# A change to a kernel

A Trainium2 kernel in Tile for eight cores. Each change is traced through the code before it is run; then its result is given, and at the end why.

## The inputs

From the reference program:

~~~python
D_MODEL = 1024
BATCH = 1
SEQ = 2048
DEPTH = 1
CHUNK = 64
D_MIX = D_MODEL
HEAD_DIM = 64
NORM_EPS = 1e-6
RWKV_WIDTH = D_MIX // 2
RWKV_HEADS = RWKV_WIDTH // HEAD_DIM
DECAY_LORA = 32
ICLR_LORA = 32
GATE_LORA = 96
RWKV_COLS = 3 * RWKV_WIDTH + DECAY_LORA + ICLR_LORA + GATE_LORA
GN_EPS = 64e-5
ATT_WIDTH = D_MIX - RWKV_WIDTH
ATT_Q_HEADS = ATT_WIDTH // HEAD_DIM
ATT_KV_HEADS = 2
ATT_GROUP = ATT_Q_HEADS // ATT_KV_HEADS
WINDOW = 128
WINDOW_CHUNKS = WINDOW // CHUNK
KEY_BAND = WINDOW_CHUNKS * CHUNK
ATT_COLS = (ATT_Q_HEADS + 2 * ATT_KV_HEADS) * HEAD_DIM
IN_COLS = RWKV_COLS + ATT_COLS
REL_BUCKETS = 32
REL_MAX_DIST = 128
NEG_INF = -1e30
N_GROUPS = 4
EXPERTS_PER_GROUP = 8
N_EXPERTS = N_GROUPS * EXPERTS_PER_GROUP
TOP_K = 2
D_EXPERT = D_MODEL // 2
ROW_BLOCK = 128
kernel_name = "hybrid_rwkv7_swa_sink_hmoe_block"
~~~

The reference program's inputs, by name, type and shape, before any split over the cores:

~~~text
x: bfloat16 [1, 2048, 1024]
c: bfloat16 [1, 1024]
ada_w: bfloat16 [1, 1024, 6144]
ada_b: bfloat16 [1, 6144]
norm1_g: bfloat16 [1, 1024]
w_in: bfloat16 [1, 1024, 2464]
rwkv_shift_mix: bfloat16 [1, 1696]
rwkv_w0: bfloat16 [1, 512]
rwkv_w2: bfloat16 [1, 32, 512]
rwkv_a0: bfloat16 [1, 512]
rwkv_a2: bfloat16 [1, 32, 512]
rwkv_g2: bfloat16 [1, 96, 512]
rwkv_k_k: bfloat16 [1, 512]
rwkv_k_a: bfloat16 [1, 512]
rwkv_r_k: bfloat16 [1, 8, 64]
rwkv_ln_w: bfloat16 [1, 512]
rwkv_ln_b: bfloat16 [1, 512]
q_norm_g: bfloat16 [1, 64]
k_norm_g: bfloat16 [1, 64]
attn_sinks: bfloat16 [1, 8]
rel_bias: bfloat16 [32, 8]
w_out: bfloat16 [1, 1024, 1024]
norm2_g: bfloat16 [1, 1024]
router_grp_w: bfloat16 [1, 1024, 4]
router_grp_b: bfloat16 [1, 4]
router_exp_w: bfloat16 [1, 1024, 32]
router_exp_b: bfloat16 [1, 32]
exp_w1: bfloat16 [1, 32, 1024, 512]
exp_w3: bfloat16 [1, 32, 1024, 512]
exp_w2: bfloat16 [1, 32, 512, 1024]
~~~

## The kernel

This version passes the check below. Parts that the changes do not touch are left out, as marked.

~~~python
import numpy as np
import ml_dtypes
import concourse.bass as bass
from concourse import mybir
from concourse.kernels.custom_comms.mesh import (
    tile_mesh_allgather_device,
    tile_mesh_alltoall_device,
)
F32, BF, I32, U32 = mybir.dt.float32, mybir.dt.bfloat16, mybir.dt.int32, mybir.dt.uint32
AF = mybir.ActivationFunctionType
OP = mybir.AluOpType
AX = mybir.AxisListType
GROUPS = [list(range(8))]
DBG = False
STOP = 99
LN20 = float(np.log(2.0**20))
C0 = float(0.5 * np.exp(-0.5))
NBLK = 39
NUNC = 16
NEG = -1e30
def input_shard_spec():
    ax = ("core_a", "core_b", "hbm")
    return {"ada_w": (None, None, ax), "ada_b": (None, ax)}
def _bucket(rel):
    half, exact = 16, 8
    b = np.where(rel > 0, half, 0)
    n = np.abs(rel)
    nf = np.maximum(n, 1).astype(np.float32)
    import math
    large = exact + (np.log(nf / np.float32(exact)) / np.float32(math.log(128 / exact)) * np.float32(half - exact)).astype(np.int32)
    large = np.minimum(large, half - 1)
    return b + np.where(n < exact, n, large)
def _consts():
    s = np.arange(128)[:, None]
    t = np.arange(128)[None, :]
    same = (s // 64) == (t // 64)
    strict = (same & (s < t)).astype(np.float32)
    incl = (same & (s <= t)).astype(np.float32)
# ... lines 39 to 47 left out
    iota = np.tile(np.arange(128)[None], (128, 1))
# ... lines 49 to 56 left out
def kernel(tc, ins, outs):
    nc = tc.nc
    PE, V, S, G = nc.tensor, nc.vector, nc.scalar, nc.gpsimd
    out = outs[0]
    pid = nc.partition_id()
    def T(pool, shape, dt, name, **kw):
        return pool.tile(list(shape), dt, name=name, tag=kw.pop("tag", name), **kw)
    def dump(name, ap, shape, dt):
        if DBG:
            d = nc.dram_tensor("dbg_" + name, list(shape), dt)
            nc.sync.dma_start(d[:], ap)
    cbf_np, cf_np, oh_np, flag_np = _consts()
    cbf_d = nc.inline_tensor(cbf_np, name="c_bf")
# ... lines 70 to 72 left out
    evc = [0]
    def evac(o, i):
        evc[0] += 1
        if evc[0] % 2:
            V.tensor_copy(o, i)
        else:
            S.copy(o, i)
    def mm(o, l, r, start, stop, **kw):
        PE.matmul(o, lhsT=l, rhs=r, start=start, stop=stop, **kw)
    from contextlib import ExitStack
    with ExitStack() as st:
        per = st.enter_context(tc.tile_pool(name="per", bufs=1))
        ap_ = st.enter_context(tc.tile_pool(name="ap", bufs=2, space=bass.MemoryType.PSUM))
        yps = [None]
        pps = [tc.alloc_tile_pool(name="pp", bufs=6, space=bass.MemoryType.PSUM)]
        def PS(name, dt=F32, alt=False, yb=False):
            if yb:
                return yps[0].tile([128, 512], dt, name=name, tag="yb")
            return (ap_ if alt else pps[0]).tile([128, 512 if dt == F32 else 1024], dt, name=name, tag="alt" if alt else "mm")
# ... lines 92 to 94 left out
        dumpc = T(per, [128, 1], F32, "dumpc")
        idb = cbf[:, 0:128]
        mask4 = cbf[:, 128:640]
        lvl = [cbf[:, 640 + 128 * i: 768 + 128 * i] for i in range(6)]
# ... lines 99 to 104 left out
        x_own = T(per, [128, 2, 1024], BF, "x_own")
        gt2r = T(per, [128, 1024], F32, "gt2r")
        wr = T(per, [128, 8, 36], BF, "wr")
        modT = T(per, [128, 48], F32, "modT")
# ... lines 109 to 111 left out
        tmp_pool = st.enter_context(tc.tile_pool(name="tmp", bufs=2))
        mix = tc.alloc_tile_pool(name="mix", bufs=1)
        stB = tc.alloc_tile_pool(name="stB", bufs=1, side="right")
        wkP = tc.alloc_tile_pool(name="wkP", bufs=1)
        stQ = tc.alloc_tile_pool(name="stQ", bufs=1)
        st1 = tc.alloc_tile_pool(name="st1", bufs=1)
# ... lines 118 to 123 left out
        flagc = T(stB, [128, 1], F32, "flagc")
        nc.sync.dma_start(prow0[0:8], ins["c"][0].rearrange("(k p) -> k p", p=128))
        S.dma_start(prow0[8:14], ins["ada_b"][0].rearrange("(k p) -> k p", p=128))
        nc.sync.dma_start(cbf[:], cbf_d[:])
        nc.sync.dma_start(x_own[:], xrow[bass.ds(pid * 256, 256), :].rearrange("(j p) d -> p j d", p=128))
        nc.sync.dma_start(x_h[:], xrow[bass.ds((pid * 256 + 1984) % 2048, 64), :])
        S.dma_start(prow0[14:22], ins["norm1_g"][0].rearrange("(k p) -> k p", p=128))
        S.dma_start(prow0[22:30], ins["norm2_g"][0].rearrange("(k p) -> k p", p=128))
        nc.sync.dma_start(ada[:, 0:4], adav[:, 0:4])
        nc.sync.dma_start(ada[:, 4:8], adav[:, 4:8])
        G.dma_start(cf[:], cf_d[:])
        G.dma_start(flagc[:], flag_d[bass.ds(pid, 1), :].rearrange("o p -> p o"))
        mhalf = T(per, [128, 3], F32, "mhalf")
        G.memset(mhalf[:], -0.5)
# ... lines 138 to 141 left out
        o = 12
        for n_, c_ in [("rwkv_w0", 4), ("rwkv_a0", 4), ("rwkv_k_k", 4), ("rwkv_k_a", 4)]:
            G.dma_start(prow1[o:o + c_], ins[n_][0].rearrange("(k p) -> k p", p=128))
            o += c_
        wv = ins["w_in"][0].rearrange("(k p) n -> p k n", p=128)
        for c_ in ((1024, 1696), (512, 1024)):
            nc.sync.dma_start(w_in[:, :, c_[0]:c_[1]], wv[:, :, c_[0]:c_[1]])
        W2A = T(stB, [64, 4, 2, 128], BF, "W2A")
        V.memset(W2A[:], 0.0)
        nc.sync.dma_start(W2A[0:32, :, 0, :], ins["rwkv_w2"][0].rearrange("l (i n) -> l i n", i=4))
        nc.sync.dma_start(W2A[32:64, :, 1, :], ins["rwkv_a2"][0].rearrange("l (i n) -> l i n", i=4))
        g2 = T(stB, [96, 512], BF, "g2")
        nc.sync.dma_start(g2[:], ins["rwkv_g2"][0])
        p0 = PS("p0", BF)
        PE.transpose(p0[:, 0:30], prow0[:], idb[0:30, 0:30])
        pc0 = T(stB, [128, 30], F32, "pc0")
        V.tensor_copy(pc0[:], p0[:, 0:30])
        sc_t = T(st1, [128, 8], F32, "sc_t")
        S.activation(sc_t[:], pc0[:, 0:8], AF.Tanh, scale=0.5)
        V.tensor_scalar(sc_t[:], sc_t[:], 0.5, 0.5, OP.mult, OP.add)
        V.tensor_mul(sc_t[:], sc_t[:], pc0[:, 0:8])
# ... lines 163 to 172 left out
        V.tensor_add(mloc[:], pav[:, :, 1], mloc[:])
        tile_mesh_allgather_device(tc, modT[:].rearrange("p (r f) -> p r f", r=8), mloc[:],
                                   "R p f -> S p R f", replica_groups=GROUPS)
        V.tensor_copy(w_in[:, 0, bass.ds(0, 2, step=1696)], modT[:, 0:2])
        for c_ in ((0, 512), (1696, 2464)):
            nc.sync.dma_start(w_in[:, :, c_[0]:c_[1]], wv[:, :, c_[0]:c_[1]])
        lnw = T(mix, [128, 512], BF, "lnw")
        lnb = T(mix, [128, 512], BF, "lnb")
# ... lines 181 to 183 left out
        rb = T(per, [128, 36], BF, "rb")
        nc.sync.dma_start(lnw[:], ins["rwkv_ln_w"][0:1].broadcast_to([128, 512]))
        nc.sync.dma_start(lnb[:], ins["rwkv_ln_b"][0:1].broadcast_to([128, 512]))
        nc.sync.dma_start(relb[:], ins["rel_bias"][:])
        nc.sync.dma_start(oh[:], oh_d[:])
        for hh in range(2):
            nc.sync.dma_start(sinkc[hh * 64:hh * 64 + 64, :],
                        ins["attn_sinks"][0].rearrange("(i a) -> a i", a=2)[hh:hh + 1].broadcast_to([64, 4]),
                        allow_slow_non_contiguous=True)
        nc.sync.dma_start(wr[:, :, 0:4], ins["router_grp_w"][0].rearrange("(k p) n -> p k n", p=128))
        nc.sync.dma_start(wr[:, :, 4:36], ins["router_exp_w"][0].rearrange("(k p) n -> p k n", p=128))
        nc.sync.dma_start(rb[:, 0:4], ins["router_grp_b"][0:1].broadcast_to([128, 4]))
        nc.sync.dma_start(rb[:, 4:36], ins["router_exp_b"][0:1].broadcast_to([128, 32]))
        zt = T(wkP, [128, 512], BF, "zt")
        G.memset(zt[:], 0.0)
        V.tensor_scalar(zt[:, 0:1], w_in[:, 7, 2463:2464], 0.0, None, OP.mult)
        dense = nc.dram_tensor("dense", [2176 * 1024], BF)
        dense_rows = dense[:].rearrange("(r d) -> r d", d=1024)
        nc.sync.dma_start(dense[:].rearrange("(p t d) -> p t d", p=128, d=512), zt[:].unsqueeze(1).broadcast_to([128, 34, 512]))
        ss = T(st1, [128, 3], F32, "ss")
        V.memset(ss[:], 1024.0)
# ... lines 205 to 229 left out
        for k in range(8):
            px = PS("px")
            sl = slice(k * 128, (k + 1) * 128)
            for q in range(2):
                mm(px[:, 0:64], x_h[:, sl], dg[0:64, 2, q, 0:64], q == 0, q == 1)
# ... lines 235 to 241 left out
        for k in range(8):
            V.tensor_scalar(hT[:, k, 0:64], xT[:, k, 0:64], G1f[:, k:k + 1], sh1f[:, k:k + 1], OP.mult, OP.add)
            if k % 2:
                V.tensor_scalar(hT[:, k, 64:320], xT[:, k, 64:320], G1[:, k:k + 1], modT[:, k:k + 1], OP.mult, OP.add)
            else:
                S.activation(hT[:, k, 64:320], xT[:, k, 64:320], AF.Identity, bias=modT[:, k:k + 1], scale=G1[:, k:k + 1])
        st1.release()
        st1 = tc.alloc_tile_pool(name="st1b", bufs=1, reuse_waits="tile")
        hTl = T(stB, [128, 8, 320], BF, "hTl")
# ... lines 251 to 256 left out
        p1 = PS("p1", BF)
        PE.transpose(p1[:, 0:64], prow1[:], idb[0:64, 0:64])
        pc = T(mix, [128, 36], F32, "pc")
        V.tensor_copy(pc[:], p1[:, 0:36])
# ... lines 261 to 273 left out
        V.memset(mh1[:], -0.5)
        def project(cols, tok, name):
            ps = PS(name)
            m = cols.stop - cols.start
            n = tok.stop - tok.start
            for k in range(8):
                mm(ps[0:m, 0:n], w_in[:, k, cols], hT[:, k, tok], k == 0, k == 7)
            return ps
        def shift(ps, m, col, o):
            t_ = tmp_pool.tile([128, 256], F32, name="sh", tag="sh")
            S.activation(t_[0:m], ps[0:m, 0:256], AF.Copy, scale=pc[0:m, col:col + 1])
            V.scalar_tensor_tensor(o, ps[0:m, 1:257], pomm[0:m, col:col + 1], t_[0:m], OP.mult, OP.add)
        lo = T(stB, [64, 256], BF, "lo")
        lof = T(stB, [64, 256], BF, "lof")
        ps = project(slice(1536, 1600), slice(63, 320), "plo")
# ... lines 289 to 292 left out
        ps = project(slice(1600, 1696), slice(63, 320), "pgl")
# ... lines 294 to 346 left out
        AR = T(wkP, [128, 4, 2, 2, 128], BF, "AR")
# ... lines 348 to 383 left out
        AKV = T(wkP, [128, 2, 8, 2, 64], BF, "AKV")
        Bk = T(wkP, [128, 2, 8, 64], BF, "Bk")
        Kk = T(wkP, [128, 2, 8, 64], BF, "Kk")
        Vt = T(wkP, [128, 2, 8, 64], BF, "Vt")
        def ttok(src, dst):
            ps = PS("ptt", BF)
            for j in range(2):
                for i in range(4):
                    PE.transpose(ps[:, (j * 4 + i) * 128:(j * 4 + i + 1) * 128], src(i, j), idb)
            pv = ps[:].rearrange("p (j h n) -> p j h n", j=2, h=8)
            for j in range(2):
                evac(dst(j), pv[:, j])
# ... lines 396 to 400 left out
        wk = tc.alloc_tile_pool(name="wk", bufs=1, reuse_waits="tile")
        X = T(wk, [128, 16, 4, 128], BF, "X")
# ... lines 403 to 420 left out
        TT = T(wk, [128, 16, 128], BF, "TT")
        P1 = T(wk, [128, 16, 128], BF, "P1")
        def b4(ap):
            return ap.unsqueeze(1).broadcast_to([128, 4, 128])
        for q in range(4):
# ... lines 426 to 432 left out
        for l in range(1, 6):
            bb = 2 ** l
            def half(ap, w):
                return ap.rearrange("p u (k w b) -> p (u k) w b", w=2, b=bb)[:, :, w, :]
            for q in range(4):
# ... lines 438 to 458 left out
        yp = tc.alloc_tile_pool(name="yp", bufs=1, space=bass.MemoryType.PSUM, reuse_waits="tile")
        pps[0] = tc.alloc_tile_pool(name="pp2", bufs=4, space=bass.MemoryType.PSUM, reuse_waits="tile")
        ps = PS("ptt", BF)
# ... lines 462 to 473 left out
        WU = T(wkP, [128, 2, 8, 2, 64], BF, "WU")
# ... lines 475 to 485 left out
        NM = T(mix, [128, 4, 4, 64], BF, "NM")
# ... lines 487 to 547 left out
        ps = PS("pva", alt=True)
# ... lines 549 to 554 left out
        for i2 in range(2):
            pn = PS("pnq", alt=True)
            mm(pn[:], bones, qsq[:, 2 * i2:2 * i2 + 2].rearrange("p a t -> p (a t)"), True, True)
            S.activation(qi[:, 2 * i2:2 * i2 + 2].rearrange("p a t -> p (a t)"), pn[:], AF.Ln, scale=1.0 / 64, bias=eps6[:])
        for g in range(2):
            pn = PS("pnk", alt=True)
            mm(pn[:, 0:320], bones, ksq[:, g], True, True)
            S.activation(ki[:, g], pn[:, 0:320], AF.Ln, scale=1.0 / 64, bias=eps6[:])
        S.activation(qi[:], qi[:], AF.Exp, scale=-0.5)
        S.activation(ki[:], ki[:], AF.Exp, scale=-0.5)
        qbd = T(stQ, [128, 16, 2, 64], F32, "qbd")
        G.memset(qbd[:], 0.0)
        khat = T(stQ, [128, 2, 320], F32, "khat")
        for hh in range(2):
            r_ = slice(hh * 64, hh * 64 + 64)
            G.tensor_tensor(qbd[r_, :, hh, :], qf[r_].rearrange("p i (c t) -> p (i c) t", c=4),
                            qi[r_].rearrange("p i (c t) -> p (i c) t", c=4), OP.mult)
        G.tensor_tensor(khat[:], kaf[:], ki[:], OP.mult)
        scr = nc.dram_tensor("relscr", [4, 128 * 191], BF)
        bsb = T(stQ, [128, 4, 191], BF, "bsb")
        for i in range(4):
# ... lines 576 to 579 left out
            evac(bsb[:, i], pr[:, 0:191])
        nc.sync.dma_start(scr[:].rearrange("i (p n) -> p i n", n=191), bsb[:])
        biast = T(stQ, [128, 2, 4, 128], BF, "biast")
        for hh in range(2):
            o_ = hh * 64 * 191 + 63
            nc.sync.dma_start(biast[hh * 64:hh * 64 + 64, 1],
                              scr[:, o_:o_ + 190 * 64].rearrange("i (q w) -> q i w", w=190)[:, :, 0:128])
        negm = T(mix, [128, 1], F32, "negm")
        V.tensor_scalar(negm[:], flagc[:], 1.0, -NEG, OP.subtract, OP.mult)
        V.tensor_copy(biast[:, 0], biast[:, 1])
        V.tensor_scalar(biast[:, 0, :, 0:64], biast[:, 1, :, 0:64], negm[:], None, OP.add)
        stB.release()
        p2 = tc.alloc_tile_pool(name="p2", bufs=1, side="right", reuse_waits="tile")
        at = tc.alloc_tile_pool(name="at", bufs=4, side="right", reuse_waits="tile")
        allm = T(p2, [128, 9, 768], BF, "allm")
        G.memset(allm[:, 0], 0.0)
        tile_mesh_allgather_device(tc, allm[:, 1:9], mine[:].rearrange("p i n -> p (i n)"),
                                   "R p f -> S p R f", replica_groups=GROUPS)
        yb = [yp.tile([128, 2, 4, 64], F32, name="yb%d" % p_, tag="yb%d" % p_) for p_ in range(2)]
        first = [True, True]
# ... lines 600 to 607 left out
        for j in range(2):
            ps = PS("prq")
            for h in range(8):
                i, p_ = h // 2, slice((h % 2) * 64, (h % 2) * 64 + 64)
                mm(ps[p_, i * 128:(i + 1) * 128], WU[:, j, h, 0], X[:, j * 8 + h, 1], True, True)
            V.tensor_add(RqT[:, :, j], ps[:].rearrange("p (i t) -> p i t", i=4), AR[:, :, j, 1])
# ... lines 614 to 640 left out
        for c in range(4):
# ... lines 642 to 645 left out
            lg = T(at, [128, 4, 128], F32, "lg")
            V.tensor_add(lg[:], ps[:].rearrange("p (i k) -> p i k", i=4), biast[:, 0 if c == 0 else 1])
            mx = T(at, [128, 4], F32, "mx")
            V.tensor_reduce(mx[:], lg[:], AX.X, OP.max)
# ... lines 650 to 656 left out
        for c in range(4):
# ... lines 658 to 665 left out
            for i in range(4):
                PE.transpose(pt[:, i * 128:(i + 1) * 128], pr_[:, i], idb)
            prT = T(at, [128, 4, 128], BF, "prT")
            S.copy(prT[:], pt[:, 0:512].rearrange("p (i q) -> p i q", i=4))
            po = PS("po", alt=True)
            for i in range(4):
                for hh in range(2):
                    mm(po[hh * 64:hh * 64 + 64, i * 64:(i + 1) * 64], Vb[:, c, (i // 2) * 64:(i // 2) * 64 + 64],
                       prT[:, i, hh * 64:hh * 64 + 64], True, True)
            S.copy(yT[:, 4:8, c * 64:(c + 1) * 64], po[:, 0:256].rearrange("p (i t) -> p i t", i=4))
        at.release()
        wk.release()
        stQ.release()
        wkP.release()
        w13p = tc.alloc_tile_pool(name="w13p", bufs=1, side="right", reuse_waits="tile")
        lt = tc.alloc_tile_pool(name="lt", bufs=1, reuse_waits="tile")
        w_out = T(lt, [128, 8, 1024], BF, "w_out")
        nc.sync.dma_start(w_out[:], ins["w_out"][0].rearrange("(k p) n -> p k n", p=128))
        w13 = T(w13p, [128, 8, 8, 2, 256], BF, "w13")
        V.tensor_copy(w13[:, :, 0, :, 0:1], allm[:, 8, 64:80].rearrange("p (m w) -> p m w", w=2).unsqueeze(3))
        pr4 = pid // 2
        hcol = (pid % 2) * 256
        for mh in range(2):
            for w_, nm in enumerate(("exp_w1", "exp_w3")):
                src = ins[nm][0].rearrange("(m f) d n -> f m d n", f=4)[bass.ds(pr4, 1), mh * 4:mh * 4 + 4, :, bass.ds(hcol, 256)]
                for m_ in range(4):
                    nc.sync.dma_start(w13[:, mh * 4 + m_, :, w_, :], src[:, m_].rearrange("o (k p) n -> p (o k) n", p=128))
        def rowb(dst, col):
            for h_ in range(2):
                pr = PS("prow")
                for k in range(4):
                    kk_ = h_ * 4 + k
                    PE.matmul(pr[:, k * 128:(k + 1) * 128], lhsT=col[:, kk_:kk_ + 1].broadcast_to([128, 128]),
                              rhs=idf, start=True, stop=True)
                evac(dst[:, h_ * 512:(h_ + 1) * 512], pr[:])
        gt1r = T(lt, [128, 1024], F32, "gt1r")
        G2r = T(lt, [128, 1024], F32, "G2r")
        sh2r = T(lt, [128, 1024], F32, "sh2r")
        x1 = T(p2, [128, 2, 1024], F32, "x1")
        rowb(gt1r, modT[:, 16:24])
        rowb(G2r, G2c)
        rowb(sh2r, modT[:, 24:32])
        rowb(gt2r, modT[:, 40:48])
        wrf = T(lt, [128, 8, 36], F32, "wrf")
        V.tensor_copy(wrf[:], wr[:])
# ... lines 711 to 716 left out
        for c in range(4):
            j, t_ = c // 2, slice((c % 2) * 64, (c % 2) * 64 + 64)
            for h in range(8):
                par, i = h % 2, h // 2
                p_ = slice(par * 64, par * 64 + 64)
                mm(yb[par][t_, j, i], RqT[p_, i, j, t_], Sl[p_, c, i * 64:(i + 1) * 64], False, True, skip_group_check=True)
        yc = T(lt, [128, 2, 4, 2, 64], F32, "yc")
# ... lines 724 to 744 left out
        for j in range(2):
            for i in range(4):
                PE.transpose(pt[:, (i * 2 + j) * 128:(i * 2 + j + 1) * 128], ytok[:, j, i * 128:(i + 1) * 128], idb)
        evac(yT[:, 0:4], pt[:].rearrange("p (i t) -> p i t", i=4))
        dump("yT", yT[:], [128, 8, 256], BF)
        for j in range(2):
            for n in range(2):
                ps = PS("pop")
                ns = slice(n * 512, (n + 1) * 512)
                for kx, k in enumerate((4, 5, 6, 7, 0, 1, 2, 3)):
                    mm(ps[:], yT[:, k, j * 128:(j + 1) * 128], w_out[:, k, ns], kx == 0, kx == 7)
                V.tensor_tensor(x1[:, j, ns], ps[:], gt1r[:, ns], OP.mult)
                G.tensor_tensor(x1[:, j, ns], x1[:, j, ns], x_own[:, j, ns], OP.add)
        dump("x1", x1[:], [128, 2, 1024], F32)
        x1T = T(lt, [128, 8, 256], F32, "x1T")
        for k in range(8):
            ps = PS("px1")
            for j in range(2):
                PE.transpose(ps[:, j * 128:(j + 1) * 128], x1[:, j, k * 128:(k + 1) * 128], idf)
            evac(x1T[:, k], ps[:, 0:256])
        ss2 = T(lt, [128, 2], F32, "ss2")
        rs2 = T(lt, [128, 2], F32, "rs2")
        junk2 = T(lt, [128, 1024], BF, "junk2", tag="ytok")
        for j in range(2):
            S.activation(junk2[:], x1[:, j], AF.Square, accum_out=ss2[:, j:j + 1])
        V.tensor_scalar(ss2[:], ss2[:], 1.0 / 1024, 1e-6, OP.mult, OP.add)
        G.tensor_tensor(rs2[:], ss2[:], mhalf[:, 0:2], OP.pow)
        h2b = T(p2, [128, 2, 1024], BF, "h2b")
        for j in range(2):
            xs = T(lt, [128, 1024], F32, "xs%d" % j)
            V.scalar_tensor_tensor(xs[:], x1[:, j], rs2[:, j:j + 1], G2r[:], OP.mult, OP.mult)
            (G if j else V).tensor_tensor(h2b[:, j], xs[:], sh2r[:], OP.add)
        lgt = T(lt, [128, 2, 40], F32, "lgt")
        V.memset(lgt[:], -3e38)
        ps = PS("prt")
        for j in range(2):
            for k in range(8):
                PE.matmul(ps[:, j * 36:(j + 1) * 36], lhsT=x1T[:, k, j * 128:(j + 1) * 128], rhs=wrg[:, k],
                          start=(k == 0), stop=(k == 7))
        Gt = T(p2, [128, 2, 32], F32, "Gt")
        for j in range(2):
            V.scalar_tensor_tensor(lgt[:, j, 0:4], ps[:, j * 36:j * 36 + 4], rs2[:, j:j + 1], rcst[:, 0:4], OP.mult, OP.add)
# ... lines 787 to 802 left out
        V.tensor_copy(gif[:], gi8[:, :, 0])
        V.tensor_tensor(goh[:], gif[:].unsqueeze(2).broadcast_to([128, 2, 4]),
                        iota[:, 0:4].unsqueeze(1).broadcast_to([128, 2, 4]), OP.is_equal)
        V.tensor_scalar(goh[:], goh[:], 1.0, -NEG, OP.subtract, OP.mult)
        for j in range(2):
            V.tensor_tensor(lgt[:, j, 8:40].rearrange("p (g e) -> p g e", g=4), lgt[:, j, 8:40].rearrange("p (g e) -> p g e", g=4),
                            goh[:, j].unsqueeze(2).broadcast_to([128, 4, 8]), OP.add)
            V.max(e8[:, j], lgt[:, j, 8:40])
            V.max_index(ei8[:, j], e8[:, j], lgt[:, j, 8:40])
        V.tensor_copy(eif[:], ei8[:, :, 0:2])
        V.tensor_tensor(ge_[:], lgt[:, :, 0:4], g8[:, :, 0:1].broadcast_to([128, 2, 4]), OP.subtract)
        S.activation(ge_[:], ge_[:], AF.Exp)
        V.tensor_reduce(gs[:], ge_[:], AX.X, OP.add)
        V.reciprocal(gs[:], gs[:])
        V.tensor_sub(ed[:], e8[:, :, 1], e8[:, :, 0])
        S.activation(ed[:], ed[:], AF.Exp)
        V.tensor_scalar(ww[:, :, 0], ed[:], 1.0, None, OP.add)
        V.reciprocal(ww[:, :, 0], ww[:, :, 0])
        V.tensor_mul(ww[:, :, 0], ww[:, :, 0], gs[:])
        V.tensor_mul(ww[:, :, 1], ww[:, :, 0], ed[:])
        for j in range(2):
            V.tensor_scalar(Gt[:, j], iota[:, 0:32], eif[:, j, 0:1], ww[:, j, 0:1], OP.is_equal, OP.mult)
            V.tensor_scalar(oh2[:, j], iota[:, 0:32], eif[:, j, 1:2], ww[:, j, 1:2], OP.is_equal, OP.mult)
            V.tensor_add(Gt[:, j], Gt[:, j], oh2[:, j])
        V.scalar_tensor_tensor(h2b[:, 0, 0:1], Gt[:, 0, 0:1], 0.0, h2b[:, 0, 0:1], OP.mult, OP.add)
        dump("Gt", Gt[:], [128, 2, 32], F32)
        dump("h2b", h2b[:], [128, 2, 1024], BF)
        gall = T(p2, [128, 16, 32], F32, "gall")
        tile_mesh_allgather_device(tc, gall[:].rearrange("p (r j) e -> p r (j e)", r=8),
                                   Gt[:].rearrange("p j e -> p (j e)"), "R p f -> S p R f", replica_groups=GROUPS, stream="gate")
        h2d = nc.dram_tensor("h2d", [128, 16 * 1024], BF)
        h2d_rows = h2d[:].rearrange("p (t d) -> (p t) d", t=16)
        tile_mesh_allgather_device(tc, h2d[:].rearrange("p (r f) -> p r f", r=8),
                                   h2b[:].rearrange("p j d -> p (j d)"), "R p f -> S p R f", replica_groups=GROUPS)
        lt.release()
        mix.release()
        w2p = tc.alloc_tile_pool(name="w2p", bufs=1, side="right", reuse_waits="tile")
        w2s = T(w2p, [128, 8, 2, 1024], BF, "w2s")
        src = ins["exp_w2"][0].rearrange("(m f) d n -> f m d n", f=4)[bass.ds(pr4, 1), :, bass.ds(hcol, 256), :]
        for m_ in range(8):
            nc.sync.dma_start(w2s[:, m_], src[:, m_].rearrange("o (k p) n -> p (o k) n", p=128))
        mo = tc.alloc_tile_pool(name="mo", bufs=1, reuse_waits="tile")
        cmask = T(mo, [128, 8, 16], F32, "cmask")
        G.memset(cmask[:], 1.0)
        G.memset(cmask[:, :, 0:1], 0.0)
        thr = T(mo, [128, 16], F32, "thr")
        V.tensor_scalar(thr[:], iota[:, 0:16], 128.0, None, OP.mult)
        gsel = T(mo, [128, 16, 8], F32, "gsel")
        V.tensor_copy(gsel[:], gall[:, :, bass.ds(pidv // 2, 8, step=4)])
        hm = T(mo, [128, 16, 8], BF, "hm")
        V.tensor_scalar(hm[:], gsel[:], 0.0, None, OP.is_gt)
        psx = PS("pcnt")
        hmf = hm[:].rearrange("p t m -> p (t m)")
        mm(psx[:, 128:256], aones, hmf, True, True)
        mm(psx[:, 0:128], triu, hmf, True, True)
        tot = T(mo, [128, 8, 16], F32, "tot")
        cum = T(mo, [128, 8, 16], F32, "cum")
        V.tensor_copy(tot[:], psx[:, 128:256].rearrange("p (t m) -> p m t", m=8))
        V.tensor_tensor_scan(cum[:].rearrange("p m t -> p (m t)"), cmask[:].rearrange("p m t -> p (m t)"),
                             tot[:].rearrange("p m t -> p (m t)"), 0.0, OP.mult, OP.add)
        cmp_ = T(mo, [128, 8, 16], F32, "cmp_")
# ... lines 864 to 875 left out
        V.tensor_tensor(cum[:], cum[:], base[:].unsqueeze(2).broadcast_to([128, 8, 16]), OP.add)
        slot = T(mo, [128, 16, 8], F32, "slot")
        V.tensor_tensor(slot[:], psx[:, 0:128].rearrange("p (t m) -> p t m", m=8), cum[:].rearrange("p m t -> p t m"), OP.add)
        V.tensor_mul(slot[:], slot[:], hm[:])
        sl1 = T(mo, [128, 16, 2], F32, "sl1")
        V.tensor_reduce(sl1[:], slot[:].rearrange("p t (g s) -> p t s g", s=2), AX.X, OP.add)
        sli = T(mo, [128, 32], I32, "sli")
        bli = T(mo, [128, 32], I32, "bli")
        blk = T(mo, [128, 32], F32, "blk")
        pos = T(mo, [128, 32], F32, "pos")
        V.tensor_copy(sli[:], sl1[:].rearrange("p t s -> p (t s)"))
        V.tensor_single_scalar(bli[:], sli[:], 7, OP.logical_shift_right)
        V.tensor_copy(blk[:], bli[:])
        V.scalar_tensor_tensor(pos[:], blk[:], -128.0, sl1[:].rearrange("p t s -> p (t s)"), OP.mult, OP.add)
        vals = T(mo, [128, 16, 2, 4], BF, "vals")
        hit = T(mo, [128, 16, 2], F32, "hit")
        wgt = T(mo, [128, 16, 2], F32, "wgt")
        V.tensor_reduce(hit[:], hm[:].rearrange("p t (g s) -> p t s g", s=2), AX.X, OP.max)
        V.tensor_reduce(wgt[:], gsel[:].rearrange("p t (g s) -> p t s g", s=2), AX.X, OP.add)
        V.tensor_copy(vals[:, :, :, 2], wgt[:])
        V.tensor_sub(vals[:, :, :, 3], wgt[:], vals[:, :, :, 2])
        V.tensor_scalar(vals[:, :, :, 0], hit[:], cf[:, 320:321], None, OP.mult)
        V.tensor_add(vals[:, :, :, 0], vals[:, :, :, 0], hit[:])
        V.tensor_mul(vals[:, :, :, 1], hit[:], iota[:, 0:16].unsqueeze(2).broadcast_to([128, 16, 2]))
        boh = T(mo, [128, 32, NBLK], BF, "boh")
        V.tensor_tensor(boh[:], iota[:, 0:NBLK].unsqueeze(1).broadcast_to([128, 32, NBLK]),
                        blk[:].unsqueeze(2).broadcast_to([128, 32, NBLK]), OP.is_equal)
        rv = T(mo, [128, 32, 4, NBLK], BF, "rv")
        vf_ = vals[:].rearrange("p t s q -> p (t s) q")
        poh = T(mo, [128, 32, 128], BF, "poh")
        for q in range(4):
            (V if q < 2 else G).tensor_tensor(rv[:, :, q], boh[:], vf_[:, :, q:q + 1].broadcast_to([128, 32, NBLK]), OP.mult)
        psl = PS("pslots")
        for t in range(32):
            V.tensor_scalar(poh[:, t], iotab[:], pos[:, t:t + 1], None, OP.is_equal)
            mm(psl[:, 0:4 * NBLK], poh[:, t], rv[:, t].rearrange("p a b -> p (a b)"), t == 0, t == 31)
        regf = T(mo, [128, NBLK, 7], F32, "regf")
        regg = T(mo, [128, NBLK], F32, "regg")
        regs = T(mo, [128, NBLK + 1], I32, "regs")
        V.tensor_tensor(regf[:], iota[:, 0:NBLK].unsqueeze(2).broadcast_to([128, NBLK, 7]),
                        cnb[:, 0:7].unsqueeze(1).broadcast_to([128, NBLK, 7]), OP.is_ge)
        V.tensor_reduce(regg[:], regf[:], AX.X, OP.add)
        V.tensor_copy(regs[:, 1:NBLK + 1], regg[:])
        V.tensor_copy(regs[:, 0:1], cnb[:, 7:8])
        lst = T(mo, [128, 4, NBLK], F32, "lst")
        V.tensor_copy(lst[:], psl[:, 0:4 * NBLK].rearrange("p (a b) -> p a b", a=4))
        ig = T(mo, [128, NBLK], I32, "ig")
        isc = T(mo, [128, NBLK], I32, "isc")
        emp = T(mo, [128, NBLK], F32, "emp")
        igf = T(mo, [128, NBLK], F32, "igf")
        iof = T(mo, [128, NBLK], F32, "iof")
        rw = T(mo, [128, NBLK], F32, "rw")
        V.tensor_scalar(emp[:], lst[:, 0], 0.5, None, OP.is_lt)
        V.scalar_tensor_tensor(igf[:], lst[:, 0], 16.0, lst[:, 1], OP.mult, OP.add)
        V.tensor_scalar(igf[:], igf[:], -16.0, None, OP.add)
        V.scalar_tensor_tensor(igf[:], emp[:], 16.0, igf[:], OP.mult, OP.add)
        V.tensor_copy(ig[:], igf[:])
        V.tensor_scalar(iof[:], emp[:], dumpc[:], None, OP.mult)
        V.tensor_add(iof[:], iof[:], igf[:])
        V.tensor_copy(isc[:], iof[:])
        V.tensor_add(rw[:], lst[:, 2], lst[:, 3])
        dump("ig", ig[:], [128, NBLK], I32)
        dump("isc", isc[:], [128, NBLK], I32)
        dump("rw", rw[:], [128, NBLK], F32)
        dump("regs", regs[:], [128, NBLK + 1], I32)
        pps[0].release()
        yp.release()
        yps[0] = tc.alloc_tile_pool(name="ydn", bufs=2, space=bass.MemoryType.PSUM, reuse_waits="tile")
        pps[0] = tc.alloc_tile_pool(name="pp3", bufs=4, space=bass.MemoryType.PSUM, reuse_waits="tile")
        mb = tc.alloc_tile_pool(name="mb", bufs=2, reuse_waits="tile")
        nb = nc.values_load(regs[0:1, 0:1], min_val=0, max_val=NBLK)
        w13f = w13[:].rearrange("p m k w n -> p (m k w n)")
        w2f = w2s[:].rearrange("p m k n -> p (m k n)")
        bst = {}
        def gather(b):
            X_ = T(mb, [128, 1024], BF, "X_", bufs=4)
            G.indirect_dma_start(X_[:], None, h2d_rows, bass.IndirectOffsetOnAxis(ap=ig[:, b:b + 1], axis=0),
                                 bounds_check=2047, oob_is_err=False)
            bst[b] = [X_]
        def up(b):
            X_ = bst[b][0]
            ev = nc.tensor.value_load(regs[0:1, 1 + b:2 + b], min_val=0, max_val=7)
            pt = PS("pxt", BF, alt=True)
            for k in range(8):
                PE.transpose(pt[:, k * 128:(k + 1) * 128], X_[:, k * 128:(k + 1) * 128], idb)
            XT = T(mb, [128, 8, 128], BF, "XT")
            V.tensor_copy(XT[:, 0:4], pt[:, 0:512].rearrange("p (k t) -> p k t", k=4))
            S.copy(XT[:, 4:8], pt[:, 512:1024].rearrange("p (k t) -> p k t", k=4))
            pu = PS("pu")
            for k in range(8):
                mm(pu[:], XT[:, k], w13f[:, bass.ds(ev * 4096 + k * 512, 512)], k == 0, k == 7)
            su = T(mb, [128, 256], F32, "su")
            S.activation(su[:], pu[:, 0:256], AF.Silu)
            hd = T(mb, [128, 256], BF, "hd")
            V.tensor_mul(hd[:], pu[:, 256:512], su[:])
            bst[b] = [ev, hd]
        def down(b):
            ev, hd = bst[b]
            pt2 = PS("pht", BF)
            for k in range(2):
                PE.transpose(pt2[:, k * 128:(k + 1) * 128], hd[:, k * 128:(k + 1) * 128], idb)
            HT = T(mb, [128, 2, 128], BF, "HT")
            V.tensor_copy(HT[:], pt2[:, 0:256].rearrange("p (k t) -> p k t", k=2))
            Y_ = T(mb, [128, 1024], BF, "Y_", bufs=4)
            for n in range(2):
                pd = PS("pd", yb=True)
                for k in range(2):
                    mm(pd[:], HT[:, k], w2f[:, bass.ds(ev * 2048 + k * 1024 + n * 512, 512)], k == 0, k == 1)
                if n:
                    V.tensor_scalar(Y_[:, 512:1024], pd[:], rw[:, b:b + 1], None, OP.mult)
                else:
                    S.activation(Y_[:, 0:512], pd[:], AF.Copy, scale=rw[:, b:b + 1])
            G.indirect_dma_start(dense_rows, bass.IndirectOffsetOnAxis(ap=isc[:, b:b + 1], axis=0), Y_[:], None,
                                 bounds_check=2175, compute_op=OP.add)
        def run(bs):
            for b in bs[:3]:
                gather(b)
            up(bs[0])
            for n_, b in enumerate(bs):
                if n_ + 3 < len(bs):
                    gather(bs[n_ + 3])
                if n_ + 1 < len(bs):
                    up(bs[n_ + 1])
                down(b)
        run(list(range(NUNC)))
        def rest(groups):
            if groups:
                with tc.If(nb > groups[0][0]):
                    run(groups[0])
                    rest(groups[1:])
        gs_ = [2, 3, 4, 6, 8]
        b0, groups = NUNC, []
        for g_ in gs_:
            groups.append(list(range(b0, b0 + g_)))
            b0 += g_
        assert b0 == NBLK
        rest(groups)
        mb.release()
        mo.release()
        w2p.release()
        w13p.release()
        fin = tc.alloc_tile_pool(name="fin", bufs=1, reuse_waits="tile")
        dview = dense[0:2048 * 1024].rearrange("(p s j f) -> p s j f", p=128, s=8, j=2)
        oview = out[0].rearrange("(r j p) d -> p r j d", j=2, p=128)
        for j in range(2):
            rcv = T(fin, [128, 8, 1024], BF, "rcv%d" % j)
            tile_mesh_alltoall_device(tc, rcv[:], dview[:, :, j, :], "R p S f -> S p R f", replica_groups=GROUPS)
            ob = T(fin, [128, 1024], BF, "ob%d" % j)
            of = T(fin, [128, 1024], F32, "of%d" % j)
            for n in range(2):
                ns = slice(n * 512, (n + 1) * 512)
                ps = PS("pfin")
                for r in range(8):
                    mm(ps[:], idb, rcv[:, r, ns], r == 0, r == 7)
                V.tensor_mul(of[:, ns], ps[:], gt2r[:, ns])
                V.tensor_add(ob[:, ns], of[:, ns], x1[:, j, ns])
            oall = T(fin, [128, 8, 1024], BF, "oall%d" % j)
            tile_mesh_allgather_device(tc, oall[:], ob[:], "R p f -> S p R f", replica_groups=GROUPS)
            (nc.sync if j else S).dma_start(oview[:, :, j, :], oall[:])
        fin.release()
        p2.release()
        pps[0].release()
        yps[0].release()
~~~

## The check

Each version is built for the chip and then run in the instruction-level simulator with its race detector on. The run must end, and the outputs must be finite and agree with the reference within bounds. A version can fail by a data race, a semaphore race, a deadlock, NaN or inf, wrong values, a read of memory that it has not written, or a refusal by the build. The simulator fills memory that was never written with NaN and refuses most reads of bytes that still belong to an earlier tile. Tile gives a tile its slot at its first write; tiles of one tag take their slots in the order in which the code first writes them, while other ready work may be reordered; a deadlock over slots is found when the kernel is built.

## Change 1, to the kernel above

~~~diff
--- before.py
+++ after.py
@@ -2,6 +2,7 @@
 import ml_dtypes
 import concourse.bass as bass
 from concourse import mybir
+from concourse.replica_groups import get_cc_xor_peer_info
 from concourse.kernels.custom_comms.mesh import (
     tile_mesh_allgather_device,
     tile_mesh_alltoall_device,
@@ -11,6 +12,7 @@
 OP = mybir.AluOpType
 AX = mybir.AxisListType
 GROUPS = [list(range(8))]
+POOL_SP = [mybir.EngineType.Pool, mybir.EngineType.SP]
 DBG = False
 STOP = 99
 LN20 = float(np.log(2.0**20))
@@ -824,19 +826,19 @@
             V.tensor_scalar(Gt[:, j], iota[:, 0:32], eif[:, j, 0:1], ww[:, j, 0:1], OP.is_equal, OP.mult)
             V.tensor_scalar(oh2[:, j], iota[:, 0:32], eif[:, j, 1:2], ww[:, j, 1:2], OP.is_equal, OP.mult)
             V.tensor_add(Gt[:, j], Gt[:, j], oh2[:, j])
-        V.scalar_tensor_tensor(h2b[:, 0, 0:1], Gt[:, 0, 0:1], 0.0, h2b[:, 0, 0:1], OP.mult, OP.add)
         dump("Gt", Gt[:], [128, 2, 32], F32)
         dump("h2b", h2b[:], [128, 2, 1024], BF)
         gall = T(p2, [128, 16, 32], F32, "gall")
         tile_mesh_allgather_device(tc, gall[:].rearrange("p (r j) e -> p r (j e)", r=8),
                                    Gt[:].rearrange("p j e -> p (j e)"), "R p f -> S p R f", replica_groups=GROUPS, stream="gate")
+        V.scalar_tensor_tensor(h2b[:, 0, 0:1], gall[:, 0, 0:1], 0.0, h2b[:, 0, 0:1], OP.mult, OP.add)
         h2d = nc.dram_tensor("h2d", [128, 16 * 1024], BF)
         h2d_rows = h2d[:].rearrange("p (t d) -> (p t) d", t=16)
         tile_mesh_allgather_device(tc, h2d[:].rearrange("p (r f) -> p r f", r=8),
                                    h2b[:].rearrange("p j d -> p (j d)"), "R p f -> S p R f", replica_groups=GROUPS)
         lt.release()
         mix.release()
-        w2p = tc.alloc_tile_pool(name="w2p", bufs=1, side="right", reuse_waits="tile")
+        w2p = tc.alloc_tile_pool(name="w2p", bufs=1, reuse_waits="tile")
         w2s = T(w2p, [128, 8, 2, 1024], BF, "w2s")
         src = ins["exp_w2"][0].rearrange("(m f) d n -> f m d n", f=4)[bass.ds(pr4, 1), :, bass.ds(hcol, 256), :]
         for m_ in range(8):
@@ -897,19 +899,20 @@
         V.tensor_scalar(vals[:, :, :, 0], hit[:], cf[:, 320:321], None, OP.mult)
         V.tensor_add(vals[:, :, :, 0], vals[:, :, :, 0], hit[:])
         V.tensor_mul(vals[:, :, :, 1], hit[:], iota[:, 0:16].unsqueeze(2).broadcast_to([128, 16, 2]))
-        boh = T(mo, [128, 32, NBLK], BF, "boh")
+        mt = tc.alloc_tile_pool(name="mt", bufs=1, reuse_waits="tile")
+        boh = T(mt, [128, 32, NBLK], BF, "boh")
         V.tensor_tensor(boh[:], iota[:, 0:NBLK].unsqueeze(1).broadcast_to([128, 32, NBLK]),
                         blk[:].unsqueeze(2).broadcast_to([128, 32, NBLK]), OP.is_equal)
-        rv = T(mo, [128, 32, 4, NBLK], BF, "rv")
+        rv = T(mt, [128, 32, 4, NBLK], BF, "rv")
         vf_ = vals[:].rearrange("p t s q -> p (t s) q")
-        poh = T(mo, [128, 32, 128], BF, "poh")
+        poh = T(mt, [128, 32, 128], BF, "poh")
         for q in range(4):
             (V if q < 2 else G).tensor_tensor(rv[:, :, q], boh[:], vf_[:, :, q:q + 1].broadcast_to([128, 32, NBLK]), OP.mult)
         psl = PS("pslots")
         for t in range(32):
             V.tensor_scalar(poh[:, t], iotab[:], pos[:, t:t + 1], None, OP.is_equal)
             mm(psl[:, 0:4 * NBLK], poh[:, t], rv[:, t].rearrange("p a b -> p (a b)"), t == 0, t == 31)
-        regf = T(mo, [128, NBLK, 7], F32, "regf")
+        regf = T(mt, [128, NBLK, 7], F32, "regf")
         regg = T(mo, [128, NBLK], F32, "regg")
         regs = T(mo, [128, NBLK + 1], I32, "regs")
         V.tensor_tensor(regf[:], iota[:, 0:NBLK].unsqueeze(2).broadcast_to([128, NBLK, 7]),
@@ -942,6 +945,7 @@
         yp.release()
         yps[0] = tc.alloc_tile_pool(name="ydn", bufs=2, space=bass.MemoryType.PSUM, reuse_waits="tile")
         pps[0] = tc.alloc_tile_pool(name="pp3", bufs=4, space=bass.MemoryType.PSUM, reuse_waits="tile")
+        mt.release()
         mb = tc.alloc_tile_pool(name="mb", bufs=2, reuse_waits="tile")
         nb = nc.values_load(regs[0:1, 0:1], min_val=0, max_val=NBLK)
         w13f = w13[:].rearrange("p m k w n -> p (m k w n)")
@@ -975,63 +979,79 @@
             for k in range(2):
                 PE.transpose(pt2[:, k * 128:(k + 1) * 128], hd[:, k * 128:(k + 1) * 128], idb)
             HT = T(mb, [128, 2, 128], BF, "HT")
-            V.tensor_copy(HT[:], pt2[:, 0:256].rearrange("p (k t) -> p k t", k=2))
+            S.copy(HT[:], pt2[:, 0:256].rearrange("p (k t) -> p k t", k=2))
             Y_ = T(mb, [128, 1024], BF, "Y_", bufs=4)
             for n in range(2):
+                ns = slice(n * 512, (n + 1) * 512)
                 pd = PS("pd", yb=True)
                 for k in range(2):
                     mm(pd[:], HT[:, k], w2f[:, bass.ds(ev * 2048 + k * 1024 + n * 512, 512)], k == 0, k == 1)
-                if n:
-                    V.tensor_scalar(Y_[:, 512:1024], pd[:], rw[:, b:b + 1], None, OP.mult)
-                else:
-                    S.activation(Y_[:, 0:512], pd[:], AF.Copy, scale=rw[:, b:b + 1])
+                V.scalar_tensor_tensor(Y_[:, ns], pd[:], rw[:, b:b + 1], gt2r[:, ns], OP.mult, OP.mult)
             G.indirect_dma_start(dense_rows, bass.IndirectOffsetOnAxis(ap=isc[:, b:b + 1], axis=0), Y_[:], None,
                                  bounds_check=2175, compute_op=OP.add)
-        def run(bs):
-            for b in bs[:3]:
-                gather(b)
+        def run(bs, after):
+            bs_ = bs + after
             up(bs[0])
             for n_, b in enumerate(bs):
-                if n_ + 3 < len(bs):
-                    gather(bs[n_ + 3])
+                if n_ + 3 < len(bs_) and bs_[n_ + 3] not in bst:
+                    gather(bs_[n_ + 3])
                 if n_ + 1 < len(bs):
                     up(bs[n_ + 1])
                 down(b)
-        run(list(range(NUNC)))
-        def rest(groups):
-            if groups:
-                with tc.If(nb > groups[0][0]):
-                    run(groups[0])
-                    rest(groups[1:])
         gs_ = [2, 3, 4, 6, 8]
         b0, groups = NUNC, []
         for g_ in gs_:
             groups.append(list(range(b0, b0 + g_)))
             b0 += g_
         assert b0 == NBLK
+        for b in range(3):
+            gather(b)
+        run(list(range(NUNC)), groups[0][:2])
+        def rest(groups):
+            if groups:
+                with tc.If(nb > groups[0][0]):
+                    after = groups[1][:2] if len(groups) > 1 else []
+                    gather((groups[0] + after)[2])
+                    run(groups[0], after)
+                    rest(groups[1:])
         rest(groups)
         mb.release()
         mo.release()
         w2p.release()
         w13p.release()
-        fin = tc.alloc_tile_pool(name="fin", bufs=1, reuse_waits="tile")
+        fin = tc.alloc_tile_pool(name="fin", bufs=1, side="right", reuse_waits="tile")
         dview = dense[0:2048 * 1024].rearrange("(p s j f) -> p s j f", p=128, s=8, j=2)
         oview = out[0].rearrange("(r j p) d -> p r j d", j=2, p=128)
-        for j in range(2):
-            rcv = T(fin, [128, 8, 1024], BF, "rcv%d" % j)
-            tile_mesh_alltoall_device(tc, rcv[:], dview[:, :, j, :], "R p S f -> S p R f", replica_groups=GROUPS)
-            ob = T(fin, [128, 1024], BF, "ob%d" % j)
-            of = T(fin, [128, 1024], F32, "of%d" % j)
+        rcv = [T(fin, [128, 8, 1024], BF, "rcv%d" % j) for j in range(2)]
+        ob = [T(fin, [128, 1024], BF, "ob%d" % j) for j in range(2)]
+        gath = [T(fin, [128, 7, 1024], BF, "gath%d" % j) for j in range(2)]
+        with tc.collective(replica_groups=GROUPS, shared_outs=[r_[:] for r_ in rcv], sems=2) as cc:
+            inc = [cc.remote_dma_broadcast_einops(rcv[j][:], dview[:, :, j, :], remote_sem=cc.sems[j],
+                                                  rearrange="R p S f -> S p R f") for j in range(2)]
+            for j in range(2):
+                cc.wait_inc(cc.sems[j], inc[j], acquire=[rcv[j][:]])
+        for j in range(2):
             for n in range(2):
                 ns = slice(n * 512, (n + 1) * 512)
                 ps = PS("pfin")
                 for r in range(8):
-                    mm(ps[:], idb, rcv[:, r, ns], r == 0, r == 7)
-                V.tensor_mul(of[:, ns], ps[:], gt2r[:, ns])
-                V.tensor_add(ob[:, ns], of[:, ns], x1[:, j, ns])
-            oall = T(fin, [128, 8, 1024], BF, "oall%d" % j)
-            tile_mesh_allgather_device(tc, oall[:], ob[:], "R p f -> S p R f", replica_groups=GROUPS)
-            (nc.sync if j else S).dma_start(oview[:, :, j, :], oall[:])
+                    mm(ps[:], idb, rcv[j][:, r, ns], r == 0, r == 7)
+                V.tensor_add(ob[j][:, ns], ps[:], x1[:, j, ns])
+            with tc.collective(replica_groups=GROUPS, shared_outs=[gath[j][:]], sems=1, stream="out",
+                               alternate_barrier_sems=True) as cc:
+                (got,) = cc.sems
+                for arm in tc.SwitchCoreId(POOL_SP, n=128):
+                    r = arm.logical % 8
+                    if r:
+                        peer = get_cc_xor_peer_info(arm.logical, r)
+                        cc.remote_dma(gath[j][:, r - 1], ob[j][:], remote_sem=got, pid=peer.peer_pid,
+                                      routing_id=peer.peer_routing_id, dma_engine_mask=peer.peer_dma_mask)
+                    else:
+                        cc.wait_entry_barrier(synchronizes=[])
+                        n_ = sum(bin(get_cc_xor_peer_info(arm.logical + q, q).peer_dma_mask).count("1") for q in range(1, 8))
+                        cc.wait_inc(got, n_, acquire=[gath[j][:]])
+                        nc.sync.dma_start(oview[:, 0, j, :], ob[j][:])
+                        nc.sync.dma_start(oview[:, 1:8, j, :], gath[j][:])
         fin.release()
         p2.release()
         pps[0].release()
~~~

### Trace

1. The diff, in order.
 - Import `get_cc_xor_peer_info`; constant `POOL_SP`.
 - The tie op on `h2b[:, 0, 0:1]` moves after the gate allgather and reads `gall` instead of `Gt`.
 - `w2p` moves from the right side to the left.
 - New left pool `mt` takes `boh`, `rv`, `poh`, `regf`; it is released before `mb` opens.
 - `down`: `HT` copied by ScalarE; `Y_` is `pd * rw * gt2r` on VectorE for both halves.
 - `run` takes `after`; gathers are prefetched across `tc.If` borders.
 - `fin` goes right; `rcv`, `ob`, `gath` exist for both j; one collective with two semaphores replaces the two alltoalls.
 - The final multiply by `gt2r` is gone; the final allgather becomes remote DMAs into one core, which alone stores `out`.

2. Tie op. Is `gall` written before its new read? The gate allgather writes all of `gall[:].rearrange("p (r j) e -> p r (j e)", r=8)`: 8 ranks of 64 values, and the op stands after it, so Tile records the read after the write. The gate values come from softmax weights; 0.0 times a finite value leaves `h2b` unchanged. Can this block VectorE in a circle? The gate gather on each core needs only `Gt`, produced earlier by VectorE on that core. No core's gate send needs the moved op. The h2d gather then follows through `h2b`. No cycle shows.

3. Pool nesting. On the left, `lt` and `mix` are released, then `w2p`, `mo`, `mt` open. `mt` closes before `mb` opens, and the closing order is `mb`, `mo`, `w2p`: last in, first out. On the right, `p2` then `w13p`, then `w13p` closes and `fin` opens; `fin` closes before `p2`. Tiles such as `regg`, `regs`, `lst` are still made in `mo` while `mt` is above it. Is any `mt` tile read after release? `regf` ends in `V.tensor_reduce(regg[:], regf[:], ...)`; `rv` and `poh` end in the `psl` matmuls; `boh` ends in the `rv` products. All stand before `mt.release()`, and `mb` has `reuse_waits="tile"`.

4. Space. `w13` is 8·8·2·256·2 = 65536 bytes per partition. `fin` is `rcv` 2·16384 = 32768, `ob` 2·2048 = 4096, `gath` 2·14336 = 28672: 65536 in all, exactly the place of `w13`. On the left, `mt` (2496 + 9984 + 8192 + 1092 bytes) now shares with `mb` instead of adding to it, so the MoE peak shrinks; `w2s` keeps its 32768 bytes. The load of `w2s` now waits for `lt`/`mix` readers, which are all earlier work and need nothing from `w2s`.

5. `down`. VectorE has one PSUM tensor (`pd`), an fp32 `[128,1]` scalar from SBUF and an SBUF tensor; the Trainium skill's PSUM page allows at most one PSUM tensor input, and this has one. All start at partition 0. `gt2r` is in `per`, filled by `rowb(gt2r, modT[:, 40:48])`: the matmul of a broadcast column with `idf` gives the same row on all partitions. Is the gate applied once? The old tail's `of = ps * gt2r` is removed, and the product distributes over the sum of expert parts. Only bf16 rounding moves. ScalarE reads bf16 from `pt2` and writes SBUF, a legal read. `ns` is defined within the new loop.

6. Prefetch by hand. Before the first run: gathers 0, 1, 2. `run(0..15, [16,17])`: n=0 gathers 3, n=12 gathers 15, n=13 gathers 16, n=14 gathers 17, n=15 has 18 < 18 false. First If, groups `[16,17]`, after `[18,19]`: the explicit gather is 18; n=0 gathers 19; `up(16)` and `up(17)` use tiles already filled. Second If, `[18,19,20]` after `[21,22]`: explicit 20, then 21, 22. Third, `[21..24]`: 23, then 24, 25, 26. Fourth, `[25..30]`: 27, then 28 to 32. Last, `[31..38]`, after empty: 33, then 34 to 38. Each block is gathered once, before its `up`.

7. Slots of `X_`: four. At n=0 blocks 1, 2, 3 are waiting and block 0's transposes precede; block 4 takes slot 0 after `up(0)`. In the first If, 16, 17, 18 are held, 19 takes the fourth. No gather needs a slot whose reader is later in the code. If the If is not taken, 16 and 17 are written and never read. Are their indices in range? Empty entries have `lst` 0: 0·16 + 0 − 16 + 16 = 0, a valid row, and all 39 columns of `ig` are written.

8. Tail receive. Each `rcv[j]` has its own semaphore and its own returned count: `cc.wait_inc(cc.sems[j], inc[j], acquire=[rcv[j][:]])`. The DMA page of the Trainium skill warns that in-flight DMAs sharing one semaphore can fill each other's count; here they do not share. `rcv` lies over `w13`; `shared_outs` and `reuse_waits="tile"` tie the remote writers to the release of the local readers, as far as the printed lines show.

9. Final gather. For arm.logical = 3, r = 3, the xor peer is 3 ^ 3 = 0; for 5, 5 ^ 5 = 0; for 11, r = 3 and the peer is 8. So every non-first core sends to the first of its group, slot r − 1 of `gath[j]`. Slots 0 to 6 are each written once. Core 0 waits for the sum over q = 1..7 of the bits of `get_cc_xor_peer_info(0 + q, q).peer_dma_mask`, the same masks that the seven senders pass. Count and senders agree if each engine posts one increment, which fits the skill's account that each participating engine posts +1 (for the remote form it does not say). The store `oview[:, 1:8]` puts slot r − 1 at rank r, rows r·256 + j·128 + p, and `ob` at rank 0: correct order.

10. Does j=1 disturb j=0? `gath[0]` and `gath[1]` are distinct, the barrier semaphores alternate, and each collective asks for its own `got`. Senders read `ob[j]`, written by both halves of the VectorE add; nothing rewrites `ob`. The core-0 stores touch disjoint j slices.

11. Could the other cores' `out` be missed? Cores 1 to 7 now never write `out`, where before each stored the whole result. If every core's copy is compared, unwritten memory would show as NaN. The printed code does not say which copy is read. The construction with `r == 0` storing everything is consistent only with the first core's copy counting.

12. Weighing. Data flow, slots, space and gather indices close. The riskiest new access is core 0's read of `gath[j]`, closed by `cc.wait_inc(got, n_, acquire=[gath[j][:]])`; the remaining risk is the unwritten output on seven cores and the hand-built collective. The forecast is a pass, with NaN in those outputs as the main alternative.

Verdict before the run: it passes the check (chance of passing: 66 in 100).

### Result

The version deadlocked.

~~~text
concourse.bass_interp.DeadlockException: Deadlock detected!
Tile X__3519 (needed by I-3518, BassTileConditionalBlock from kernel.py::1012) is waiting for a slot of tag 'X_' (without tag= or offset=, a tile's tag is its name) of pool 'mb' (bufs=4); all of that tag's slots are held by X__3280, X__3335, X__3408, X__3446.
If the tiles on a line above must be live at the same time, raise bufs= for their tag or give some of them another tag.
Core 0, ins I-5696, BassTileRelease from test.py::544 deadlocked waiting for instruction I-3536, InstMatmult from kernel.py::964 to complete in instruction I-5696
Core 0, ins I-5696, BassTileRelease from test.py::544 deadlocked waiting for instruction I-3533, InstMatmult from kernel.py::964 to complete in instruction I-5696
Core 0, ins I-5702, BassTileRelease from concourse/ke
~~~

## Trying a fix

The message says the tile X__3519, first written inside conditional block I-3518, finds the four 'X_' slots held. The id gaps 55, 73, 38, 72 fit gathers 16, 17, 18, 19, then the second If, whose explicit gather is 20. A tile written outside an If and read inside it is released only after that If, and `rest(groups[1:])` nests every later If inside. So 16 and 17 stay held through the first If, 18 and 19 through the second. The `after` prefetch set this off. Five borders pin 16, 17, 18, 19, 21, 22, 25, 26, 31, 32: ten slots. Local gathers need three at once; keeping the original ring of four gives 14. `ev` and `hd` cross no border. The message is cut at its third release line.

~~~diff
--- before.py
+++ after.py
@@ -953,5 +953,5 @@
         bst = {}
         def gather(b):
-            X_ = T(mb, [128, 1024], BF, "X_", bufs=4)
+            X_ = T(mb, [128, 1024], BF, "X_", bufs=14)
             G.indirect_dma_start(X_[:], None, h2d_rows, bass.IndirectOffsetOnAxis(ap=ig[:, b:b + 1], axis=0),
                                  bounds_check=2047, oob_is_err=False)
~~~

In the last If ten slots are pinned and four serve 33 to 38, so no gather waits for an outer release. Ten more slots cost 20480 bytes. The unchanged kernel kept `boh`, `rv`, `poh` and `regf`, 21764 bytes, below `mb`; `mt` now gives that back, so the MoE total stays under what already fitted. The remaining risk is the hand-built final collective, which the deadlock hid: its entry barrier, counts and the single stored output. Chance of passing: 77 in 100.

The patched version deadlocked.

~~~text
concourse.bass_interp.DeadlockException: Deadlock detected!
Tile X__3519 (needed by I-3518, BassTileConditionalBlock from kernel.py::1012) is waiting for a slot of tag 'X_' (without tag= or offset=, a tile's tag is its name) of pool 'mb' (bufs=14); only 4 of that tag's slots are held (by X__3280, X__3335, X__3408, X__3446), but this control-flow block can't start until as many are free as its body uses.
If the tiles on a line above must be live at the same time, raise bufs= for their tag or give some of them another tag.
Core 0, ins I-5696, BassTileRelease from test.py::544 deadlocked waiting for instruction I-3536, InstMatmult from kernel.py::964 to complete in instruction I-5696
Core 0, ins I-5696, BassTileRelease from test.py::544 deadlocked waiting for instruction I-3533, InstMatmult from kernel.py::964 to complete in instruction I-5696
[cut]
~~~

### A second try, on top of the first

The first try fell short: it counted live tiles, but with bufs=14 the same block I-3518 still cannot start, although only four slots are held. The message says of this block that it can't start until as many slots of the tag are free as its body uses. The second If's body, nested ones included, first writes blocks 20 to 38, 19 tiles, likely claiming the whole ring, while 16, 17, 18, 19 are held until Ifs end. More bufs lets the body use more. One cure fits both runs: hold no tile of a rotating tag across a border. The crossers are the first two of each group: 16, 17, 18, 19, 21, 22, 25, 26, 31, 32. Each gets a tag of its own; the rest keep 'X_' with four slots, free at each border.

~~~diff
--- before.py
+++ after.py
@@ -953,5 +953,6 @@
         bst = {}
         def gather(b):
-            X_ = T(mb, [128, 1024], BF, "X_", bufs=14)
+            cross = any(b in g_[:2] for g_ in groups)
+            X_ = T(mb, [128, 1024], BF, "X_%d" % b if cross else "X_", bufs=1 if cross else 4)
             G.indirect_dma_start(X_[:], None, h2d_rows, bass.IndirectOffsetOnAxis(ap=ig[:, b:b + 1], axis=0),
                                  bounds_check=2047, oob_is_err=False)
~~~

Each crossing tag is written once and has one slot, so no block waits on it. At every border the earlier 'X_' tiles have had their transposes in the same body or in one that encloses it, so all four slots come free, as in the kernel that passed. `groups` exists before the first gather. Ten tags plus four slots cost the same 14 slots, which fitted the count against `mt`. The unseen risk stays the final collective. Chance of passing: 80 in 100.

The patched version passed the check.

The run confirms that giving the crossers their own tags cures the fault; the patched version was not run on a chip. Every prefetch stays, for 20480 more bytes per partition. The first forecast's "so no gather waits for an outer release" was wrong. The claim on the ring ("likely") is inferred: the first If's body writes 21 tiles, with 16 and 17 held, and is not the block named. No other printed tile of `mb` crosses a border.

## Why change 1 failed

Two rules decide the case. An `X_` tile that is gathered before a `tc.If` and read inside it stays held until that whole conditional block is done. And, as the second message puts it, the waiting block can't start until as many slots of the tag are free as its body uses; the run with `bufs=14` shows that a count of live tiles is not enough.

The two meet in `rest(groups[1:])`, which stands inside `with tc.If(...)`. Tiles 16 and 17 return only when the first If ends, which contains the waiting block, and tiles 18 and 19 only when the waiting block itself ends. How the checker counts the use of a nested body is not printed. What the last run bears out is that it is enough here for the rotating tag to have nothing held across a border.

In the passing kernel `run` gathered `bs[:3]` itself, inside its own If, so no `X_` tile crossed a border and all four slots could come free before each block.

On a chip. The build stops while the instructions are being ordered, so no program exists and nothing reaches a chip.

The trace in hindsight. Step 7 went wrong. It said "16, 17, 18 are held, 19 takes the fourth. No gather needs a slot whose reader is later in the code." It stopped at the first If and treated slots as freed by the last read in code order, as in straight-line code. Step 6 had already listed "explicit 20" for the second If, but the slots were not counted there. Step 12 carried the error on when it counted slots among the things that close.

Steps 11 and 12 made unwritten outputs on seven cores the main alternative. The patched version keeps that tail and passes the check, so this is no fault there. Step 8 hedged only the order of the remote writes after the readers of `w13`; on the receive itself it is right, since `cc.wait_inc` makes this core's later reads of `rcv[j]` wait for the count. Step 9's pairing and steps 4 and 6's counts hold on recounting.

To carry over. When a change prefetches tiles across nested `tc.If` borders, count the slots of their tag at the start of each inner block. Count every tile made outside an enclosing block and read in it as held until that block ends, and give such tiles tags of their own: more slots in a shared rotating tag may not help, because the block waits for as many as its body uses.
